# A change to a kernel

A Trainium2 kernel in Tile. Each change is traced through the code before it is run; then its result is given, and at the end why.

## The inputs

From the reference program:

~~~python
D_MODEL = 1024
BATCH = 1
SEQ = 2048
DEPTH = 1
N_GROUPS = 4
GROUP_WIDTH = D_MODEL // N_GROUPS
HEADS_PER_GROUP = 4
HEAD_DIM = GROUP_WIDTH // HEADS_PER_GROUP
DIFF_QK_DIM = HEAD_DIM // 2
D_FF = 4 * D_MODEL
CHUNK = 64
Q_BLOCK = 128
CONV_WIDTH = 4
NORM_EPS = 1e-6
IN_WIDTHS = (GROUP_WIDTH,) * 4 + (GROUP_WIDTH,) * 3 + (GROUP_WIDTH,) * 4 + (HEADS_PER_GROUP,) + (GROUP_WIDTH,) * 4 + (HEADS_PER_GROUP,) * 2
IN_COLS = 15 * GROUP_WIDTH + 3 * HEADS_PER_GROUP
kernel_name = "hybrid_parallel_groups_hgrn2_diff_fox_mlstm"
_drawn_inputs = setup_inputs
def setup_inputs(seed: int = 0) -> dict:
    key = jax.random.key(seed)
    ks = jax.random.split(key, 24)
    D, G, H, L = D_MODEL, GROUP_WIDTH, HEADS_PER_GROUP, DEPTH
    nrm = jax.random.normal
    f32 = jnp.float32
    return {
        "x": nrm(ks[0], (BATCH, SEQ, D), f32),
        "c": nrm(ks[1], (BATCH, D), f32),
        "w_ada": nrm(ks[2], (L, D, 6 * D), f32) * 0.5 * D ** -0.5,
        "b_ada": 0.01 * nrm(ks[3], (L, 6 * D), f32),
        "norm_mix_gain": 1.0 + 0.05 * nrm(ks[4], (L, D), f32),
        "norm_ff_gain": 1.0 + 0.05 * nrm(ks[5], (L, D), f32),
        "w_in": nrm(ks[6], (L, D, IN_COLS), f32) * D ** -0.5,
        "w_out": nrm(ks[7], (L, D, D), f32) * D ** -0.5,
        "hg_lb_logits": 0.5 * nrm(ks[8], (L, G), f32),
        "hg_norm_gain": 1.0 + 0.05 * nrm(ks[9], (L, HEAD_DIM), f32),
        "diff_qn_gain": 1.0 + 0.05 * nrm(ks[10], (L, DIFF_QK_DIM), f32),
        "diff_kn_gain": 1.0 + 0.05 * nrm(ks[11], (L, DIFF_QK_DIM), f32),
        "diff_lambda": 0.1 * nrm(ks[12], (L, 4, DIFF_QK_DIM), f32),
        "diff_sub_gain": 1.0 + 0.05 * nrm(ks[13], (L, HEAD_DIM), f32),
        "fox_qn_gain": 1.0 + 0.05 * nrm(ks[14], (L, HEAD_DIM), f32),
        "fox_kn_gain": 1.0 + 0.05 * nrm(ks[15], (L, HEAD_DIM), f32),
        "fox_f_bias": jnp.linspace(1.0, 4.0, H, dtype=f32)[None, :] + 0.01 * nrm(ks[16], (L, H), f32),
        "mlstm_conv": nrm(ks[17], (L, CONV_WIDTH, 2 * G), f32) * CONV_WIDTH ** -0.5,
        "mlstm_i_bias": 0.01 * nrm(ks[18], (L, H), f32),
        "mlstm_f_bias": jnp.linspace(3.0, 6.0, H, dtype=f32)[None, :] + 0.01 * nrm(ks[19], (L, H), f32),
        "w_ff1": nrm(ks[20], (L, D, D_FF), f32) * D ** -0.5,
        "w_ff2": nrm(ks[21], (L, D_FF, D), f32) * D_FF ** -0.5,
    }
def setup_inputs(seed=0):
    import zlib
    import numpy as np
    out = dict(_drawn_inputs(seed))
    spreads = {}
    factors = {'b_ada': 3.581,
     'norm_mix_gain': 4.061,
     'hg_norm_gain': 8.0,
     'diff_qn_gain': 8.0,
     'diff_kn_gain': 8.0,
     'diff_lambda': 5.894,
     'diff_sub_gain': 36.481,
     'fox_qn_gain': 21.798,
     'fox_kn_gain': 23.573,
     'mlstm_i_bias': 200.0,
     'norm_ff_gain': 8.0,
     'mlstm_conv': 3.647}
    for name, (base, spread) in spreads.items():
        noise = np.random.default_rng([zlib.crc32(name.encode()), seed]).standard_normal(out[name].shape)
        drawn = base * np.exp(spread * noise) if base else spread * noise
        out[name] = __import__('jax').numpy.asarray(drawn.astype(out[name].dtype))
    for name, factor in factors.items():
        out[name] = (out[name] * factor).astype(out[name].dtype)
    return out
~~~

## The kernel

This version passes the check below. Parts that the changes do not touch are left out, as marked.

~~~python
from collections import deque
from contextlib import ExitStack
import concourse.bass as bass
import concourse.tile as tile
from concourse import mybir
from concourse._compat import with_exitstack
from concourse.masks import make_identity
F32 = mybir.dt.float32
F32R = mybir.dt.float32r
BF16 = mybir.dt.bfloat16
U8 = mybir.dt.uint8
AF = mybir.ActivationFunctionType
ALU = mybir.AluOpType
AX = mybir.AxisListType
PSUM = bass.MemoryType.PSUM
DRAM = bass.MemoryType.DRAM
P = 128
S = 2048
D = 1024
# ... lines 20 to 22 left out
HD = 64
DQ = 32
DFF = 4096
CT = 512
NC = S // CT
TB = CT // P
# ... lines 29 to 38 left out
class Slots:
    def __init__(self, tiles, name=""):
        self.tiles = list(tiles)
        self.free_ = deque(range(len(self.tiles)))
        self.name = name
        self.low = len(self.tiles)
    def get(self):
        if not self.free_:
            raise RuntimeError(f"no slot left in {self.name}")
        i = self.free_.popleft()
        self.low = min(self.low, len(self.free_))
        return i
    def put(self, *idx):
        self.free_.extend(idx)
    def __getitem__(self, i):
        return self.tiles[i]
@with_exitstack
def hybrid_block(ctx: ExitStack, tc: tile.TileContext, a: dict, out: bass.AP, dbg: dict):
    nc = tc.nc
    cnt = [0]
    def nm(s):
        cnt[0] += 1
        return f"{s}_{cnt[0]}"
# ... lines 62 to 64 left out
    cp = ctx.enter_context(tc.tile_pool(name="const", bufs=1))
    sm = ctx.enter_context(tc.tile_pool(name="small", bufs=2))
    wp = ctx.enter_context(tc.tile_pool(name="weights", bufs=1))
    dr = ctx.enter_context(tc.tile_pool(name="scratch", bufs=1, space=DRAM))
    pp = ctx.enter_context(tc.tile_pool(name="psum", bufs=1, space=PSUM))
    ap = ctx.enter_context(tc.tile_pool(name="arena", bufs=1))
    NFA, NFB, NLS, NST, KST = dbg.get("mem", (14, 18, 15, 4, 2))
    AR = ap.tile([P, (28 + NLS) * 512], F32R, name="AR")
    LW = NFA * 512 + NFB * 520
    AF_ = ap.tile([P, max(LW + NST * KST * WCOLS, 17408)], F32, name="AF")
    hTh = AR[:, 0:4096].rearrange("p (k t) -> p k t", k=KT)
    hTl = AR[:, 4096:8192].rearrange("p (k t) -> p k t", k=KT)
    def cutup(arena, w0, n, w):
        return Slots([arena[:, w0 + i * w:w0 + (i + 1) * w] for i in range(n)])
# ... lines 79 to 83 left out
    FA = cutup(AF_, 0, NFA, CT)
    FB = cutup(AF_, NFA * 512, NFB, 520)
# ... lines 86 to 88 left out
        w = tw[0]
        tw[0] += n
        assert tw[0] <= LW
        return AF_[:p, w:w + n]
    banks = [pp.tile([P, 512], F32, name=f"bank{i}") for i in range(8)]
    rings = dbg.get("st", (2, 2, 1, 3, 0))
# ... lines 95 to 100 stand in the diff
        s.put(i)
        return s[i]
    def small(shape, tag, bufs=2, dtype=F32):
        return sm.tile(shape, dtype, tag=tag, name=nm(tag), bufs=bufs)
    ident = cp.tile([P, P], F32, name="ident")
    make_identity(nc, ident)
    identb = cp.tile([P, P], BF16, name="identb")
    nc.gpsimd.tensor_copy(identb, ident)
    ones = cp.tile([P, P], F32, name="ones")
# ... lines 110 to 112 left out
    cols = cp.tile([P, 96], F32, name="cols")
# ... lines 114 to 119 left out
    pst = ps("R")
    nc.tensor.transpose(pst[:, :64], rows1, ident[:64, :64])
    nc.vector.tensor_copy(cols[:, 0:64], pst[:, :64])
    cact = cp.tile([P, KT], F32, name="cact")
# ... lines 124 to 126 left out
    nc.vector.reciprocal(ce, ce)
    nc.vector.tensor_mul(cact, cols[:, R_C:R_C + 8], ce)
    whi = Slots([wp.tile([P, KT, WCOLS], F32R, name=f"whi{i}") for i in range(2)])
    wlo = Slots([wp.tile([P, KT, WCOLS], F32R, name=f"wlo{i}") for i in range(2)])
    def ring(s):
        i = s.get()
        s.put(i)
        return s[i]
    def soon(key):
        return tc.high_priority(dbg.get("soon", {}).get(key, 0))
    def split_w(r, h, l, e=None):
        if (e or dbg.get("hi", "act")) == "act":
            nc.scalar.activation(h, r, AF.Copy)
# ... lines 140 to 142 left out
    def load_w(pieces, n, stage=raws):
        h, l = ring(whi), ring(wlo)
        step = stage[0].shape[1] // n
        for k0 in range(0, KT, step):
            ks = slice(k0, k0 + step)
# ... lines 148 to 160 left out
    def ada_first(g):
        po = ps("S")
# ... lines 163 to 183 left out
        pm = ps("R")
# ... lines 185 to 190 left out
    def newton(o, ss, inv_n, n):
        ms = small([P, 32], "nw_ms")[:, :n]
# ... lines 193 to 200 left out
    def prep_load(c):
        xs = []
        for tb in range(TB):
# ... lines 204 to 211 left out
        for tb, pair in enumerate(xs):
# ... lines 213 to 218 left out
        for tb, pair in enumerate(xs):
# ... lines 220 to 224 left out
    x0 = prep_load(0)
# ... lines 226 to 310 left out
    bones = cp.tile([P, P], F32, name="bones")
# ... lines 312 to 319 left out
    maskn = cp.tile([P, P], BF16, name="maskn")
# ... lines 321 to 324 left out
    maskp = cp.tile([P, P], BF16, name="maskp")
    nc.gpsimd.tensor_copy(maskp, tmpm2)
    NR = H * TB
    blk = cp.tile([NR, TB], F32, name="blk")
    nc.vector.tensor_reduce(blk, ident[:NR, :NR].rearrange("p (h b) -> p b h", b=TB), AX.X, ALU.add)
    hsel = cp.tile([NR, H], F32, name="hsel")
    nc.vector.tensor_reduce(hsel, ident[:NR, :NR].rearrange("p (h b) -> p h b", b=TB), AX.X, ALU.add)
    lmask = {}
    lms = [setup_tile(P, 64) for _ in range(2)]
    lm1s = setup_tile(P, 64)
    nc.vector.memset(lm1s, 1.0)
    for m in (1, 2, 4, 8, 16):
        nb = P // (2 * m)
        t1, t2, t3 = (t.rearrange("p (b m) -> p b m", m=m) for t in (lm1s, *lms))
        nc.gpsimd.affine_select(t2, t1, pattern=[[-2 * m, nb], [0, m]], compare_op=ALU.is_ge, fill=0.0, base=0,
                                channel_multiplier=1)
        nc.gpsimd.affine_select(t3, t2, pattern=[[2 * m, nb], [0, m]], compare_op=ALU.is_ge, fill=0.0, base=m - 1,
                                channel_multiplier=-1)
        lm = cp.tile([P, 64], U8, name=f"lmask{m}")
        nc.gpsimd.tensor_copy(lm, lms[1])
        lmask[m] = lm
    def positions():
        for c in range(NC):
            pi_, pr = FA[0][0:1, :].bitcast(mybir.dt.int32), FA[1 + c % 2][0:1, :]
            nc.gpsimd.iota(pi_, pattern=[[1, CT]], base=c * CT, channel_multiplier=0)
            nc.vector.tensor_copy(pr, pi_)
            for u in range(2):
                nc.sync.dma_start(kD_d[c][u][384:388, :].rearrange("(o g) t -> o g t", o=1),
                                  pr.unsqueeze(1).broadcast_to([1, H, CT]))
# ... lines 354 to 356 left out
        for h in range(H):
            nc.vector.memset(slr[:, h * 1024:(h + 1) * 1024], SLOPES[h])
        for c in range(NC):
            for u in range(2):
                nc.sync.dma_start(qB_d[c][u][P:P + 4, :].rearrange("(o g) t -> o (g t)", o=1), negr)
# ... lines 362 to 371 stand in the diff
        nc.vector.memset(fsum, 0.0)
        mprev = small([P, H], "mprev", 3)
        nc.vector.memset(mprev, 0.0)
        mstate = [mprev]
        gz = [None] * NC
        def store_y(k, c, src, scale=None):
            hi, lo = ring(KS), ring(KS)
            if scale is None:
                nc.scalar.activation(hi, src, AF.Copy)
                nc.vector.tensor_sub(lo, src, f32(hi))
            else:
                nc.scalar.activation(hi, src, AF.Copy, scale=scale)
# ... lines 384 to 386 left out
            if "yT" in dbg:
                nc.sync.dma_start(dbg["yT"][k * P:(k + 1) * P, c * CT:(c + 1) * CT], f32(hi))
        def dense_cm(W, j):
            h, l = W
            o = ps("D")
# ... lines 392 to 397 left out
        def dense_tm(W, tb, n, hT=(hTh, hTl)):
            h, l = W
            hTh, hTl = hT
            o = ps("D")
            t = slice(tb * P, (tb + 1) * P)
# ... lines 403 to 417 left out
        def logsig(o, x, n):
            e = small([P, n], f"lsg{n}")
# ... lines 420 to 423 left out
        def tok(i, w):
            return FB[i][:, :TB * w].rearrange("p (b w) -> p b w", w=w)
        def rotate(xs, k, pt):
            o = ps(pt)
            for tb in range(TB):
                nc.tensor.transpose(o[:, tb * P:(tb + 1) * P], FB[xs[tb][k // 4]][:, (k % 4) * P:(k % 4 + 1) * P], ident)
            return o
        def modulate(o, hi, lo, g, sh):
            f = FB.get()
            with soon("b"):
                nc.scalar.activation(FB[f][:, :512], o, AF.Identity, scale=g, bias=sh)
            nc.vector.tensor_copy(hi, FB[f][:, :512])
            nc.gpsimd.tensor_tensor(lo, FB[f][:, :512], f32(hi), ALU.subtract)
# ... lines 437 to 443 stand in the diff
            for pair in xs:
                FB.put(*pair)
            for u in range(2):
                us = slice(u * 4, u * 4 + 4)
                nc.sync.dma_start(hh_d[c][:, us], f32(hTh[:, us]))
                nc.sync.dma_start(hl_d[c][:, us], f32(hTl[:, us]))
        def dense_norm(c0, gw, st):
# ... lines 451 to 453 left out
            st["ss"] = ss = small([P, TB, ng], f"qss{gw}")
            for tb in range(TB):
                o = dense_tm(W, tb, G)
                zz = FB[z[tb // 2]][:, (tb % 2) * G:(tb % 2 + 1) * G]
                with soon("b"):
                    nc.scalar.activation(zz, o[:, :G], AF.Copy)
                sq = FB.get()
                nc.scalar.activation(FB[sq][:, :G], zz, AF.Square)
                nc.vector.tensor_reduce(ss[:, tb, :], FB[sq][:, :G].rearrange("p (g w) -> p g w", w=gw), AX.X, ALU.add)
                FB.put(sq)
                yield
        def normed(st, gw, each):
# ... lines 466 to 468 left out
            r = small([P, TB, ng], f"qrs{gw}")
            newton(r.rearrange("p t g -> p (t g)"), ss.rearrange("p t g -> p (t g)"), 1.0 / gw, TB * ng)
            for u in range(2):
                g = slice(u * hg, (u + 1) * hg)
                zr = FB.get()
                for i in range(2):
                    zz = FB[z[i]][:, :CT].rearrange("p (b g w) -> p b g w", b=2, w=gw)[:, :, g, :]
                    nc.gpsimd.tensor_tensor(FB[zr][:, i * G:(i + 1) * G].rearrange("p (b w g) -> p b g w", b=2, w=gw), zz,
                                            r[:, 2 * i:2 * i + 2, g].unsqueeze(3).broadcast_to([P, 2, hg, gw]), ALU.mult)
                yield
                o = ps("R")
                for tb in range(TB):
                    nc.tensor.transpose(o[:, tb * P:(tb + 1) * P], tok(zr, P)[:, tb], ident)
                each(u, o)
                FB.put(zr)
                yield
            FB.put(*z)
        def split(o, gain):
            hi, lo = ring(KS), ring(KS)
            with soon("b"):
                nc.scalar.activation(hi, o, AF.Copy, scale=gain)
# ... lines 490 to 507 left out
        def load_head(c, srcs):
            res = []
# ... lines 510 to 528 left out
                o = ps("S")
# ... lines 530 to 551 left out
        def inverse(zc):
# ... lines 553 to 560 left out
            res = []
# ... lines 562 to 569 left out
        def pv(pls, J, kv, vi, oT, h):
            po = ps("O")
            nsb = 2 * J + 2
            for m in range(nsb // 2):
                last = m == nsb // 2 - 1
                o = ps("T")
                for u in range(2):
                    sb = 2 * m + u
                    for tb in range(2):
                        if last and u == 1 and tb == 0:
                            continue
                        e, _ = pls[tb][sb // 4]
# ... lines 582 to 609 left out
        def fox_rot(c, dk, st):
            def each(u, o):
                hi, lo = split(o, col(R_FK) if dk else gfq)
                A, B = (kA_d, kB_d) if dk else (qA_d, qB_d)
# ... lines 614 to 627 left out
            o = ps("R")
# ... lines 629 to 650 left out
        def fox_attn(c):
            oT = [FA.get(), FA.get()]
            zc = small([P, H * TB], "att_zc", 3)
            for h in range(H):
# ... lines 655 to 659 left out
                for j2 in range(2):
                    J = 2 * c + j2
                    pls = []
                    for tb in range(2):
                        t = slice((2 * j2 + tb) * P, (2 * j2 + tb + 1) * P)
# ... lines 665 to 667 left out
                        pls.append(scores(mm, 2 * J + tb, zc[:, zi:zi + 1]))
                        yield
                    yield from pv(pls, J, kv, 2, oT, h)
                    for pl in pls:
                        FA.put(*[e for e, _ in pl])
                    yield
                QS.put(*q)
                for row in kv:
                    LS.put(*row)
            for j, rz in enumerate(inverse(zc)):
                sg = FA.get()
                nc.sync.dma_start(FA[sg], sg_d[c][j])
                nc.gpsimd.tensor_tensor(FA[oT[j]], FA[oT[j]], FA[sg], ALU.mult)
                FA.put(sg)
                nc.vector.tensor_tensor(FA[oT[j]], FA[oT[j]], rz, ALU.mult)
                store_y(4 + j, c, FA[oT[j]])
            FA.put(*oT)
        def diff_rot(c, dk, st):
            def each(u, o):
                hi, lo = split(o, col(R_DK) if dk else gdq)
                d = (kD_d if dk else qD_d)[c][u]
                for i, part in enumerate((hi, hi, lo) if dk else (hi, lo, hi)):
                    nc.sync.dma_start(d[i * P:(i + 1) * P], part)
            yield from normed(st, DQ, each)
        def diff_attn(c):
            oT = [FA.get(), FA.get()]
            zc = small([P, H * TB], "att_zc", 3)
            for h in range(H):
# ... lines 696 to 700 left out
                for j2 in range(2):
                    J = 2 * c + j2
                    pls = []
                    for tb in range(2):
                        t = slice((2 * j2 + tb) * P, (2 * j2 + tb + 1) * P)
                        zi = h * TB + 2 * j2 + tb
                        two, z = [], (zc[:, zi:zi + 1], small([P, 1], "att_z1", 4))
                        for m in range(2):
                            mm = [(QS[q[m]][0:97, t], lambda p, m=m: LS[kv[p][m]][0:97])]
                            two.append(scores(mm, 2 * J + tb, z[m]))
                            yield
# ... lines 712 to 721 stand in the diff
                    for pl in pls:
                        FA.put(*[e for e, _ in pl])
                    yield
                QS.put(*q)
                for row in kv:
                    LS.put(*row)
            for j, rz in enumerate(inverse(zc)):
                x = FA[oT[j]]
                nc.vector.tensor_tensor(x, x, rz, ALU.mult)
                sq = FA.get()
                r = FA[sq]
                nc.scalar.activation(r, x, AF.Square)
                o = ps("T")
                nc.tensor.matmul(o, bones, r, start=True, stop=True)
                nc.vector.tensor_scalar(r, o, 1.0 / HD, EPS, ALU.mult, ALU.add)
                nc.scalar.activation(r, r, AF.Ln)
                nc.scalar.activation(r, r, AF.Exp, scale=-0.5)
                nc.vector.scalar_tensor_tensor(x, x, gsub, r, ALU.mult, ALU.mult)
# ... lines 740 to 749 stand in the diff
                for e in range(2):
                    rw = slice(e * HD, (e + 1) * HD)
                    rhs = FB[r][rw, rt]
                    if m:
# ... lines 754 to 759 stand in the diff
        def mlstm_gates(c):
            g = gz[c]
            lx = small([P, TB, 4], "mlx")
            nc.vector.tensor_copy(lx, g[:, :, 8:12])
            lf = small([P, TB * 4], "mlf")
            logsig(lf, lx.rearrange("p t h -> p (t h)"), TB * 4)
            o = ps("R")
            nc.tensor.matmul(o[:, :16], triu, lf, start=True, stop=True)
            bm = small([P, 32], "mbm")
            nc.vector.tensor_copy(bm[:, 0:16], o[:, :16])
            v = small([P, TB, 4], "mv")
            nc.vector.tensor_sub(v, g[:, :, 4:8], bm[:, 0:16].rearrange("p (t h) -> p t h", h=4))
            o = ps("R")
# ... lines 773 to 777 left out
            o = ps("R")
            nc.tensor.transpose(o[:, :16], cmr, ident[:16, :16])
            FB.put(f)
            nc.vector.tensor_copy(bm[:, 16:32], o[:, :16])
            o = ps("R")
            nc.tensor.matmul(o[:, :32], elast, bm, start=True, stop=True)
            lst = small([P, 32], "mlst")
            nc.vector.tensor_copy(lst, o[:, :32])
            gt = small([P, TB, 4], "m_g")
            gl = small([P, TB, 4], "m_gl")
            ex = small([P, 4, TB, 4], "m_ex")
            for tb in range(TB):
                s4 = slice(tb * 4, tb * 4 + 4)
                c4 = slice(16 + tb * 4, 16 + tb * 4 + 4)
# ... lines 792 to 794 left out
                mn = small([P, H], "mprev", 3)
# ... lines 796 to 802 left out
            wx = small([P, 4, TB, 4], "m_wx")
            nc.scalar.activation(wx, ex, AF.Exp)
            return v, gt, wx
        def mlstm_dense(c, j, st):
            W = win2(O_MQ + j * P, O_MK + j * P)
            st["x"] = []
            for blk in range(2):
# ... lines 810 to 814 left out
                with soon("b"):
                    nc.scalar.activation(xe[:, 3:3 + CT], o, AF.Copy)
                nc.vector.tensor_copy(halo[:, r, :], xe[:, CT:CT + 3])
                st["x"].append(xi)
                yield
            W = win2(O_MV + j * P, O_MO + j * P)
            vv, og = st["vo"] = FB.get(), FB.get()
            for tb in range(TB):
                o = dense_tm(W, tb, G)
                d = tok(vv, 130)[:, tb].rearrange("p (h w) -> p h w", w=65)
                with soon("b"):
                    nc.scalar.activation(d[:, :, 0:HD], o[:, :P].rearrange("p (h w) -> p h w", w=HD), AF.Copy)
                    nc.gpsimd.memset(d[:, :, HD:HD + 1], 1.0)
                    nc.vector.tensor_copy(tok(og, P)[:, tb], o[:, P:G])
                yield
        def mlstm(c, j, st):
            if j == 0:
                gates_of[c] = mlstm_gates(c)
            v, gt, wx = gates_of[c]
            hs = slice(2 * j, 2 * j + 2)
            vv, og = st["vo"]
            qk = []
            for blk in range(2):
# ... lines 838 to 843 left out
                for t in range(1, 4):
                    nc.vector.scalar_tensor_tensor(y, xe[:, t:t + CT], col(R_CV + 4 * t + r), y, ALU.mult, ALU.add)
                s = FB[si][:, :CT]
                sigmoid(s, y)
                if blk == 0:
                    nc.vector.scalar_tensor_tensor(y, y, HD ** -0.5, s, ALU.mult, ALU.mult)
                else:
                    nc.gpsimd.tensor_tensor(y, y, s, ALU.mult)
                FB.put(xi, si)
                qk.append(yi)
                yield
            q, kc = qk
            kt = FB.get()
            o = ps("R")
# ... lines 858 to 864 stand in the diff
                dg, dd = FB.get(), FB.get()
                nc.gpsimd.tensor_tensor(FB[dg][:, :512].rearrange("p (b h t) -> p b h t", h=2, t=P),
                                        ident.unsqueeze(1).unsqueeze(1).broadcast_to([P, 2, 2, P]),
                                        gt[:, 2 * t2:2 * t2 + 2, hs].unsqueeze(3).broadcast_to([P, 2, 2, P]), ALU.mult)
                po = ps("R")
                nc.tensor.matmul(po, ones, FB[dg][:, :512], start=True, stop=False)
                nc.tensor.matmul(po, identb, maskp.unsqueeze(1).broadcast_to([P, H, P]), start=False, stop=True)
                for i, tb in enumerate(tbs):
                    for e in range(2):
                        cs = slice((2 * i + e) * P, (2 * i + e + 1) * P)
# ... lines 875 to 920 stand in the diff
            store_y(6 + j, c, o)
            FB.put(q, kc, kt, vv, og, hT)
            yield
        def hgrn_dense(c, j, st):
            W = win2(O_HF + j * P, O_HQ + j * P)
            st["fq"] = []
            for blk in range(2):
                o = dense_cm(W, blk)
                st["fq"].append(FB.get())
                with soon("b"):
                    nc.scalar.activation(FB[st["fq"][blk]][:, :CT], o, AF.Copy)
                yield
            W = win2(O_HI + j * P, O_HG + j * P)
            vv, gg = st["vg"] = FB.get(), FB.get()
            for tb in range(TB):
                o = dense_tm(W, tb, G)
                with soon("b"):
                    nc.scalar.activation(tok(vv, P)[:, tb], o[:, :P], AF.Copy)
                    nc.vector.tensor_copy(tok(gg, P)[:, tb], o[:, P:G])
                yield
        def hgrn(c, j, st):
            f_, qq = st["fq"]
            vv, gg = st["vg"]
            kk, t_, bb = FB.get(), FB.get(), FB.get()
            f, e, t, l = FB[f_][:, :CT], FB[kk][:, :CT], FB[t_][:, :CT], FB[bb][:, :CT]
# ... lines 946 to 952 left out
            nc.vector.tensor_scalar(e, e, nomlb[:, j:j + 1], omlb[:, j:j + 1], ALU.mult, ALU.add)
            for tb in range(TB):
                cs = slice(tb * P, (tb + 1) * P)
                nc.vector.tensor_tensor_scan(l[:, cs], ones, t[:, cs], 0.0, ALU.mult, ALU.add)
            FB.put(t_, f_)
# ... lines 958 to 960 left out
            FB.put(gs)
            yield
            dec = small([P, TB], "h_dec")
            qe, kd, kt = FB.get(), FB.get(), FB.get()
            nc.scalar.activation(FB[qe][:, :CT], FB[bb][:, :CT], AF.Exp)
            nc.vector.tensor_copy(dec, tok(qe, P)[:, :, P - 1])
            nc.gpsimd.tensor_mul(FB[qe][:, :CT], FB[qe][:, :CT], FB[qq][:, :CT])
            nc.gpsimd.tensor_tensor(tok(kd, P), tok(bb, P)[:, :, P - 1:P].broadcast_to([P, TB, P]), tok(bb, P),
                                    ALU.subtract)
            nc.scalar.activation(FB[kd][:, :CT], FB[kd][:, :CT], AF.Exp)
            nc.gpsimd.tensor_mul(FB[kd][:, :CT], FB[kd][:, :CT], FB[kk][:, :CT])
            o = ps("R")
            for tb in range(TB):
                nc.tensor.transpose(o[:, tb * P:(tb + 1) * P], FB[kd][:, tb * P:(tb + 1) * P], ident)
            nc.scalar.activation(FB[kt][:, :CT], o, AF.Copy)
# ... lines 976 to 985 stand in the diff
                    x = FB[i][:, :CT].rearrange(how, w=2, m=m, b=nb)
                    return x[:, 0], x[:, 1]
                x = FB.get()
                xl, xr = halves(x, lay)
                bl_, br_ = halves(bb)
                r = bl_[:, :, :, m - 1:m].broadcast_to([P, TB, nb, m])
                nc.gpsimd.tensor_tensor(xl, r, bl_, ALU.subtract)
                nc.gpsimd.tensor_tensor(xr, br_, r, ALU.subtract)
# ... lines 994 to 1040 stand in the diff
            nc.gpsimd.tensor_tensor(ov, ov, r.unsqueeze(2).broadcast_to([P, TB * 2, HD]), ALU.mult)
            nc.gpsimd.tensor_tensor(FB[oo][:, :CT], FB[oo][:, :CT], FB[gg][:, :CT], ALU.mult)
            o = ps("R")
            for tb in range(TB):
                nc.tensor.transpose(o[:, tb * P:(tb + 1) * P], tok(oo, P)[:, tb], ident)
            store_y(j, c, o, scale=col(R_HG))
            FB.put(kk, bb, qq, vv, gg, qe, kt, oo, *at)
            yield
        gate1 = []
        def gate_rows(s, dst):
            for u in range(2):
                dg = FB.get()
                o = ps("R")
# ... lines 1054 to 1057 left out
                nc.scalar.activation(dst[u], o, AF.Copy)
                FB.put(dg)
        def w_out_dense(c, st, u):
# ... lines 1061 to 1072 left out
            xs = [FB.get() for _ in range(TB)]
            st["x"].append(xs)
            for tb in range(TB):
                t0 = c * CT + tb * P
                nc.sync.dma_start(FB[xs[tb]][:, :512], a["x"][0, t0:t0 + P, u * 512:(u + 1) * 512])
            for n in range(2):
                W = load_w([(0, a["w_out"][0][:, u * 512 + n * G:u * 512 + (n + 1) * G])], G)
                ns = slice(n * G, (n + 1) * G)
                for tb in range(TB):
                    o = dense_tm(W, tb, G, st["h"])
                    f = FB.get()
                    with soon("b"):
                        nc.vector.tensor_tensor(FB[f][:, :G], o[:, :G], FB[gate1[u]][:, ns], ALU.mult)
                    x = FB[xs[tb]][:, ns]
                    nc.gpsimd.tensor_add(x, x, FB[f][:, :G])
                    FB.put(f)
                    if n == 1:
                        nc.sync.dma_start(x1_d[c * TB + tb][:, u * 512:(u + 1) * 512], FB[xs[tb]][:, :512])
                    yield
        def second_norm(c, st):
            xs = list(zip(*st["x"]))
# ... lines 1094 to 1109 left out
        def weave(*gens):
            gens = [[g, n, 0.0] for g, n in gens if g is not None]
# ... lines 1112 to 1123 left out
        def with_ada(gen, n):
            for i, _ in enumerate(gen):
                if 2 <= i < 2 + n:
                    b = next(ada_blocks, None)
                    if b is not None:
                        f = [FB.get() for _ in range(3)]
                        ada(b, FB[f[0]][:, :G], [FB[q][:, :512] for q in f[1:]])
                        FB.put(*f)
                yield
        ada_blocks = iter(range(8, 24))
        left = []
        def strand_b():
            rest = None
            xs = x0
            for c in range(NC):
                yield from weave((prep(c, xs), 4), (rest, 4))
# ... lines 1140 to 1142 left out
                yield from dense_norm(O_FK, HD, fk)
                yield from weave((fox_values(c), 4), (fox_rot(c, True, fk), 4))
                yield from weave((dense_norm(O_FQ, HD, fq), 4), (forget(c), 2))
# ... lines 1146 to 1149 left out
                if c + 1 < NC:
                    xs = prep_load(c + 1)
                yield from dense_norm(O_DQ, DQ, dq)
                if c + 1 < NC:
                    prep_norm(xs)
                rest = then(diff_rot(c, False, dq), lambda c=c: qkv_done[c].__setitem__(1, True))
            w, nrest = 0, 4
            for c in range(NC):
                for u in range(4):
                    us = slice(u * 2, u * 2 + 2)
                    nc.sync.dma_start(f32(hTh[:, us]), hh_d[c][:, us])
                    nc.sync.dma_start(f32(hTl[:, us]), hl_d[c][:, us])
                for dense, tail, j in ((mlstm_dense, mlstm, 0), (mlstm_dense, mlstm, 1), (hgrn_dense, hgrn, 0),
# ... lines 1163 to 1169 stand in the diff
                    st = {}
                    yield from weave((w_out_dense(w, st, 0), 8), (rest, nrest))
                    yield from w_out_dense(w, st, 1)
                    rest, nrest = second_norm(w, st), 9
                    w += 1
            left.append((rest, st["h"][0] is hTh))
# ... lines 1176 to 1186 left out
        cost = {"a": dbg.get("ratio", 1.0), "b": 1.0}
        while live:
            s = min(live, key=lambda q: done[q])
            try:
                if dbg.get("pri") == s:
                    with tc.high_priority(dbg.get("prio")):
# ... lines 1193 to 1203 left out
        lows = {"FA": FA.low, "FB": FB.low, "LS": LS.low, "steps": done}
    if dbg.get("stop") == "mix":
        return lows
    HT = S // 2
    HB = HT // P
    rest, low = left[0]
# ... lines 1210 to 1214 left out
    rr = Slots([AR[:, 16384 + 1024 * i:16384 + 1024 * (i + 1)].rearrange("p (j t) -> p j t", j=2) for i in range(4)])
    rf = Slots([AF_[:, 512 * i:512 * (i + 1)] for i in range(4)])
    gate2 = AF_[:, 2048:3072]
    stage = Slots([AF_[:, 3072 + 1024 * i:4096 + 1024 * i] for i in range(3)])
    X = Slots([AF_[:, 6144 + 1024 * i:7168 + 1024 * i] for i in range(3)])
    acc = AF_[:, 9216:9216 + HB * D].rearrange("p (t n) -> p t n", n=D)
# ... lines 1221 to 1250 left out
        for tb in range(TB):
# ... lines 1252 to 1314 left out
~~~

## The check

Each version is built for the chip and then run in the instruction-level simulator with its race detector on. The run must end, and the outputs must be finite and agree with the reference within bounds. A version can fail by a data race, a semaphore race, a deadlock, NaN or inf, wrong values, a read of memory that it has not written, or a refusal by the build. The simulator fills memory that was never written with NaN and refuses most reads of bytes that still belong to an earlier tile. Tile gives a tile its slot at its first write; tiles of one tag take their slots in the order in which the code first writes them, while other ready work may be reordered; a deadlock over slots is found when the kernel is built. The race detector takes semaphore waits and drains, with what follows from them, as order. Queue order serves between TensorE's matmuls and transposes, except in the row-tile case below; on another engine it does not order a compute instruction's write after an earlier compute instruction's read, whatever the distance. It also counts as data races, when nothing orders them, two engines on one PSUM bank and 32-partition quadrant, reads included; two matmuls from different row tiles of one tiling mode into one bank and quadrant; and two Pool instructions in which different Q7 cores both read or both write the same 16 partitions, the cores being counted from each operand's start partition. A wait on an engine's compute instruction covers its earlier compute instructions. Most reads of SBUF or PSUM bytes last written under another tensor's name are refused, padding included.

## Change 1, to the kernel above

~~~diff
--- before.py
+++ after.py
@@ -95,6 +95,7 @@
     psl = {}
     for tag, n, b in zip("STODR", rings, (sum(rings[:i]) for i in range(5))):
         psl[tag] = Slots(banks[b:b + n]) if n else psl["D"]
+    psl["O"] = Slots([b[:, i * 256:(i + 1) * 256] for b in psl["O"].tiles for i in range(2)])
     def ps(tag):
         s = psl[tag]
         i = s.get()
@@ -362,10 +363,12 @@
                 nc.sync.dma_start(qD_d[c][u][384:388, :].rearrange("(o g) t -> o (g t)", o=1),
                                   slr[:, u * 2048:(u + 1) * 2048])
     if True:
-        Cst = cp.tile([P, 2, 2, 65], F32, name="Cst")
-        nc.vector.memset(Cst, 0.0)
-        Hst = cp.tile([P, 2, 2, HD], F32, name="Hst")
-        nc.vector.memset(Hst, 0.0)
+        cst, hst = [], []
+        for j in range(2):
+            cst.append(small([P, 65], f"cst{j}"))
+            hst.append(small([P, HD], f"hst{j}"))
+            nc.vector.memset(cst[j], 0.0)
+            nc.vector.memset(hst[j], 0.0)
         halo = cp.tile([P, 4, 3], F32, name="halo")
         nc.vector.memset(halo, 0.0)
         fsum = cp.tile([H, 1], F32, name="fsum")
@@ -437,7 +440,7 @@
             FB.put(f)
         def prep(c, xs):
             for k in range(KT):
-                o = rotate(xs, k, "R" if c else "".join(t * n for t, n in zip("RDSTO", rings[4:] + rings[3:4] + rings[:3]))[k])
+                o = rotate(xs, k, "R" if c else "DDDSSTTD"[k])
                 modulate(o, hTh[:, k, :], hTl[:, k, :], A1[:, k:k + 1], mod[:, k:k + 1])
                 if k % 2 == 1:
                     yield
@@ -712,10 +715,9 @@
                         ro = small([P, 1], "att_ro", 4)
                         nc.vector.reciprocal(ro, z[1])
                         nc.vector.tensor_scalar(ro, ro, z[0], nlam, ALU.mult, ALU.mult)
-                        for i, ((e0, w), (e1, _)) in enumerate(zip(*two)):
-                            eng = nc.gpsimd if i in dbg.get("pc", ()) else nc.vector
-                            eng.scalar_tensor_tensor(FA[e0][:, :w], FA[e1][:, :w], ro, FA[e0][:, :w], ALU.mult,
-                                                           ALU.add)
+                        for (e0, w), (e1, _) in zip(*two):
+                            x0, x1 = FA[e0][:, :w], FA[e1][:, :w]
+                            nc.vector.scalar_tensor_tensor(x0, x1, ro, x0, ALU.mult, ALU.add)
                             FA.put(e1)
                         pls.append(two[0])
                     yield from pv(pls, J, kv, 2, oT, h)
@@ -740,10 +742,9 @@
                 FA.put(sq)
                 store_y(2 + j, c, x)
             FA.put(*oT)
-        def pair_scores(l, r, tbs, half=None, m=None):
+        def pair_scores(l, r, tbs, banks, half=None, m=None):
             n = half or P
             w = 64 if m else n
-            banks = [ps("R"), ps("R")]
             for i, tb in enumerate(tbs):
                 t0 = tb * P
                 lt, rt = (slice(t0, t0 + P),) * 2 if half is None else (slice(t0, t0 + half), slice(t0 + half, t0 + P))
@@ -754,6 +755,23 @@
                         rhs = rhs.rearrange("p (b w m) -> p w b m", w=2, m=m)[:, 1]
                     nc.tensor.matmul(banks[e][:n, i * w:(i + 1) * w], FB[l][rw, lt], rhs, start=True, stop=True)
             return [b[:n, :len(tbs) * w].rearrange("p (b t) -> p b t", t=w) for b in banks]
+        def new_state(state, pc, w, dec):
+            sl = FB.get()
+            res = [state[0]]
+            for tb in range(TB):
+                new = FB[sl][:, tb * w:(tb + 1) * w] if tb < TB - 1 else small([P, w], state[1])
+                nc.vector.scalar_tensor_tensor(new, res[tb], dec[:, tb:tb + 1], pc[:, tb * w:(tb + 1) * w], ALU.mult,
+                                               ALU.add)
+                res.append(new)
+            return res, sl
+        def outer(l, r, w):
+            pc = ps("R")
+            for tb in range(TB):
+                for e in range(2):
+                    b = e * HD
+                    nc.tensor.matmul(pc[b:b + HD, tb * w:(tb + 1) * w], FB[l][:, tb * P + b:tb * P + b + HD], r(tb)[:, e],
+                                     start=True, stop=True)
+            return pc
         def win2(c0, c1):
             return load_w([(0, w_in[:, c0:c0 + P]), (P, w_in[:, c1:c1 + P])], G)
         gates_of = {}
@@ -858,7 +876,17 @@
             for tb in range(TB):
                 nc.tensor.transpose(o[:, tb * P:(tb + 1) * P], FB[kc][:, tb * P:(tb + 1) * P], ident)
             nc.scalar.activation(FB[kt][:, :CT], o, AF.Copy)
+            kw = FB[kt][:, :CT].rearrange("p (b h w) -> p b h w", h=2, w=HD)
+            nc.gpsimd.tensor_tensor(kw, kw, wx[:, 2, :, hs].unsqueeze(3).broadcast_to([P, TB, 2, HD]), ALU.mult)
+            dec = small([P, TB], "m_dec")
+            for e in range(2):
+                nc.vector.tensor_copy(dec[e * HD:(e + 1) * HD], wx[e * HD:(e + 1) * HD, 1, :, 2 * j + e])
+            def vd(tb):
+                return tok(vv, 130)[:, tb].rearrange("p (h w) -> p h w", w=65)
+            S, sl = new_state((cst[j], f"cst{j}"), outer(kt, vd, 65), 65, dec)
+            cst[j] = S[TB]
             sigmoid(FB[og][:, :CT], FB[og][:, :CT])
+            yield
             hT = FB.get()
             for t2 in range(2):
                 tbs = (2 * t2, 2 * t2 + 1)
@@ -875,46 +903,38 @@
                         nc.scalar.activation(FB[dd][:, cs], po[:, cs], AF.Exp, scale=-1.0,
                                              bias=v[:, tb, 2 * j + e:2 * j + e + 1])
                 FB.put(dg)
-                pe = pair_scores(kc, q, tbs)
+                pe = pair_scores(kc, q, tbs, [ps("R"), ps("R")])
                 for e in range(2):
                     dv = FB[dd][:, :512].rearrange("p (b h t) -> p h b t", h=2, t=P)[:, e]
                     nc.vector.tensor_tensor(dv, pe[e], dv, ALU.mult)
                 yield
+                b2 = slice(2 * t2, 2 * t2 + 2)
+                po = [ps("R")[:, :260].rearrange("p (u b w) -> p u b w", u=2, w=65) for _ in range(2)]
                 for i, tb in enumerate(tbs):
                     t = slice(tb * P, (tb + 1) * P)
-                    vd = tok(vv, 130)[:, tb]
-                    pn = ps("R")
                     for e in range(2):
-                        nc.tensor.matmul(pn[:, e * 65:(e + 1) * 65], FB[dd][:, (2 * i + e) * P:(2 * i + e + 1) * P],
-                                         vd[:, e * 65:(e + 1) * 65], start=True, stop=True)
-                    nc.tensor.matmul(pn[:, 256:386], FB[q][:, t], Cst[:, j].rearrange("p e w -> p (e w)"), start=True,
-                                     stop=True)
-                    kw_ = FB.get()
-                    kw = FB[kw_][:, 0:P].rearrange("p (h w) -> p h w", w=HD)
-                    nd = FB[kw_][:, P:P + 130].rearrange("p (h w) -> p h w", w=65)
-                    nc.gpsimd.tensor_tensor(kw, FB[kt][:, t].rearrange("p (h w) -> p h w", w=HD),
-                                            wx[:, 2, tb, hs].unsqueeze(2).broadcast_to([P, 2, HD]), ALU.mult)
-                    nc.vector.tensor_tensor(nd, pn[:, 256:386].rearrange("p (h w) -> p h w", w=65),
-                                            wx[:, 0, tb, hs].unsqueeze(2).broadcast_to([P, 2, 65]), ALU.mult)
-                    nc.vector.tensor_add(nd, pn[:, 0:130].rearrange("p (h w) -> p h w", w=65), nd)
-                    dn = small([P, 2], "m_dn")
-                    nc.vector.scalar_tensor_tensor(dn, nd[:, :, 64], -1.0, nd[:, :, 64], ALU.mult, ALU.max)
-                    nc.vector.tensor_max(dn, dn, wx[:, 3, tb, hs])
-                    nc.vector.reciprocal(dn, dn)
-                    hv = tok(hT, P)[:, tb]
-                    nc.gpsimd.tensor_tensor(hv.rearrange("p (h w) -> p h w", w=HD), nd[:, :, 0:HD],
-                                            dn.unsqueeze(2).broadcast_to([P, 2, HD]), ALU.mult)
-                    nc.gpsimd.tensor_tensor(hv, hv, tok(og, P)[:, tb], ALU.mult)
-                    pc = ps("R")
-                    nc.tensor.matmul(pc[:, 0:130], kw.rearrange("p h w -> p (h w)"), vd, start=True, stop=True)
-                    for e in range(2):
-                        b = e * HD
-                        cs = Cst[b:b + HD, j, e, :]
-                        nc.vector.scalar_tensor_tensor(cs, cs, wx[b:b + HD, 1, tb, 2 * j + e:2 * j + e + 1],
-                                                       pc[b:b + HD, e * 65:(e + 1) * 65], ALU.mult, ALU.add)
-                    FB.put(kw_)
-                    yield
-                FB.put(dd)
+                        nc.tensor.matmul(po[e][:, 0, i], FB[dd][:, (2 * i + e) * P:(2 * i + e + 1) * P], vd(tb)[:, e],
+                                         start=True, stop=True)
+                        rw = slice(e * HD, (e + 1) * HD)
+                        nc.tensor.matmul(po[e][:, 1, i], FB[q][rw, t], S[tb][rw], start=True, stop=True)
+                nd_ = FB.get()
+                nd = FB[nd_][:, 0:260].rearrange("p (b h w) -> p b h w", h=2, w=65)
+                for e in range(2):
+                    ne = nd[:, :, e]
+                    nc.vector.tensor_tensor(ne, po[e][:, 1], wx[:, 0, b2, 2 * j + e].unsqueeze(2).broadcast_to([P, 2, 65]),
+                                            ALU.mult)
+                    nc.vector.tensor_add(ne, po[e][:, 0], ne)
+                dn = small([P, 2, 2], "m_dn")
+                nc.vector.scalar_tensor_tensor(dn, nd[:, :, :, 64], -1.0, nd[:, :, :, 64], ALU.mult, ALU.max)
+                nc.vector.tensor_max(dn, dn, wx[:, 3, b2, hs])
+                nc.vector.reciprocal(dn, dn)
+                hv = tok(hT, P)[:, b2]
+                nc.gpsimd.tensor_tensor(hv.rearrange("p b (h w) -> p b h w", w=HD), nd[:, :, :, 0:HD],
+                                        dn.unsqueeze(3).broadcast_to([P, 2, 2, HD]), ALU.mult)
+                nc.gpsimd.tensor_tensor(hv, hv, tok(og, P)[:, b2], ALU.mult)
+                FB.put(nd_, dd)
+                yield
+            FB.put(sl)
             o = ps("R")
             for tb in range(TB):
                 nc.tensor.transpose(o[:, tb * P:(tb + 1) * P], tok(hT, P)[:, tb], ident)
@@ -976,10 +996,10 @@
             FB.put(kd)
             yield
             at = [FB.get(), FB.get()]
-            pe = pair_scores(kk, qq, range(TB))
+            pe = pair_scores(kk, qq, range(TB), [ps("R"), ps("R")])
             for e in range(2):
                 nc.vector.tensor_tensor(tok(at[e], P), pe[e], ident.unsqueeze(1).broadcast_to([P, TB, P]), ALU.mult)
-            for m in (1, 2, 4, 8, 16, 32, 64):
+            def level(m):
                 nb = P // (2 * m)
                 lay = "p (c w b m) -> p w c b m" if m == 32 else "p (c b w m) -> p w c b m"
                 def halves(i, how="p (c b w m) -> p w c b m"):
@@ -994,47 +1014,51 @@
                 nc.scalar.activation(FB[x][:, :CT], FB[x][:, :CT], AF.Exp)
                 nc.vector.tensor_tensor(xl, xl, halves(kk)[0], ALU.mult)
                 nc.vector.tensor_tensor(xr, xr, halves(qq)[1], ALU.mult)
-                pe = pair_scores(x, x, range(TB), 64) if m >= 32 else pair_scores(x, x, range(TB), m=m)
-                for e in range(2):
-                    A = tok(at[e], P)
-                    if m == 64:
-                        nc.scalar.activation(A[0:64, :, 64:128], pe[e], AF.Copy)
-                    elif m == 32:
-                        nc.scalar.activation(A[0:32, :, 32:64], pe[e][0:32, :, 0:32], AF.Copy)
-                        nc.scalar.activation(A[64:96, :, 96:128], pe[e][32:64, :, 32:64], AF.Copy)
-                    else:
-                        with soon("b"):
-                            nc.vector.copy_predicated(A.rearrange("p c (b w m) -> p w c b m", w=2, m=m)[:, 1],
-                                                      lmask[m].rearrange("p (b m) -> p b m", m=m).unsqueeze(1).broadcast_to([P, TB, nb, m]),
-                                                      pe[e].rearrange("p c (b m) -> p c b m", m=m))
-                FB.put(x)
-                yield
+                return x
+            for ms in ((1, 2), (4, 8), (16, 32), (64,)):
+                xs = [level(m) for m in ms]
+                two = [ps("R"), ps("R")]
+                pes = [pair_scores(x, x, range(TB), [b[:, i * 256:(i + 1) * 256] for b in two], *((64, None) if m >= 32 else (None, m)))
+                       for i, (m, x) in enumerate(zip(ms, xs))]
+                for m, pe in zip(ms, pes):
+                    for e in range(2):
+                        A = tok(at[e], P)
+                        if m == 64:
+                            nc.scalar.activation(A[0:64, :, 64:128], pe[e], AF.Copy)
+                        elif m == 32:
+                            nc.scalar.activation(A[0:32, :, 32:64], pe[e][0:32, :, 0:32], AF.Copy)
+                            nc.scalar.activation(A[64:96, :, 96:128], pe[e][32:64, :, 32:64], AF.Copy)
+                        else:
+                            nb = P // (2 * m)
+                            with soon("b"):
+                                nc.vector.copy_predicated(
+                                    A.rearrange("p c (b w m) -> p w c b m", w=2, m=m)[:, 1],
+                                    lmask[m].rearrange("p (b m) -> p b m", m=m).unsqueeze(1).broadcast_to([P, TB, nb, m]),
+                                    pe[e].rearrange("p c (b m) -> p c b m", m=m))
+                FB.put(*xs)
+                yield
+            def vt(tb):
+                return tok(vv, P)[:, tb].rearrange("p (h w) -> p h w", w=HD)
+            S, sl = new_state((hst[j], f"hst{j}"), outer(kt, vt, HD), HD, dec)
+            hst[j] = S[TB]
+            yield
             oo = FB.get()
             ss = small([P, TB, 2], "h_ss")
-            held = psl["D"].get()
-            o = psl["D"][held]
+            o = [ps("R")[:, :256].rearrange("p (b w) -> p b w", w=HD) for _ in range(2)]
             for tb in range(TB):
                 t = slice(tb * P, (tb + 1) * P)
-                vt = tok(vv, P)[:, tb]
-                nc.tensor.matmul(o[:, t], FB[qe][:, t], Hst[:, j].rearrange("p e w -> p (e w)"), start=True, stop=False)
                 for e in range(2):
-                    nc.tensor.matmul(o[:, tb * P + e * HD:tb * P + (e + 1) * HD], FB[at[e]][:, t],
-                                     vt[:, e * HD:(e + 1) * HD], start=False, stop=(e == 1))
-                pc = ps("R")
-                nc.tensor.matmul(pc[:, 0:P], FB[kt][:, t], vt, start=True, stop=True)
-                for e in range(2):
-                    b = e * HD
-                    hs = Hst[b:b + HD, j, e, :]
-                    nc.vector.scalar_tensor_tensor(hs, hs, dec[b:b + HD, tb:tb + 1], pc[b:b + HD, b:b + HD], ALU.mult,
-                                                   ALU.add)
-                yield
+                    rw = slice(e * HD, (e + 1) * HD)
+                    nc.tensor.matmul(o[e][:, tb], FB[qe][rw, t], S[tb][rw], start=True, stop=False)
+                    nc.tensor.matmul(o[e][:, tb], FB[at[e]][:, t], vt(tb)[:, e], start=False, stop=True)
+            FB.put(sl)
             sq = FB.get()
-            nc.scalar.activation(FB[sq][:, :CT], o, AF.Square)
+            for e in range(2):
+                nc.scalar.activation(tok(sq, P)[:, :, e * HD:(e + 1) * HD], o[e], AF.Square)
+                nc.scalar.activation(tok(oo, P)[:, :, e * HD:(e + 1) * HD], o[e], AF.Copy)
             nc.vector.tensor_reduce(ss.rearrange("p t h -> p (t h)"), FB[sq][:, :CT].rearrange("p (g w) -> p g w", w=HD),
                                     AX.X, ALU.add)
             FB.put(sq)
-            nc.scalar.activation(FB[oo][:, :CT], o, AF.Copy)
-            psl["D"].put(held)
             r = small([P, TB * 2], "h_rs")
             newton(r, ss.rearrange("p t h -> p (t h)"), 1.0 / HD, TB * 2)
             ov = FB[oo][:, :CT].rearrange("p (g w) -> p g w", w=HD)
@@ -1163,7 +1187,7 @@
                                        (hgrn_dense, hgrn, 1)):
                     st = {}
                     yield from weave((dense(c, j, st), 6), (rest, nrest))
-                    rest, nrest = with_ada(tail(c, j, st), 2), 11 if tail is mlstm else 15
+                    rest, nrest = with_ada(tail(c, j, st), 2), 8 if tail is mlstm else 8
                 while w < attn_done[0] and w < c or c == NC - 1 and w < NC:
                     while attn_done[0] <= w:
                         yield "wait"
~~~

### Trace

1. Hunks in diff order.
 - `psl["O"]` becomes 256-column halves of its bank.
 - `Cst`/`Hst` become rotating `small` tiles `cst{j}` [P,65] and `hst{j}` [P,64], bufs 2.
 - `prep` names its tags `"DDDSSTTD"`.
 - `diff_attn`: Vector-only combine, locals `x0, x1`.
 - `pair_scores` takes its banks as an argument.
 - `new_state` and `outer` are new: state chain in an FB slot, outer products in one R bank.
 - `mlstm`: scaled keys in place, tag `m_dec`, states first, two row blocks per PSUM pair.
 - `hgrn`: levels in pairs, states first, two output banks, no held D slot.
 - `weave` weights 11/15 become 8/8.

2. Ring numbers. `rings` (2,2,1,3,0): S = banks 0-1, T = 2-3, O = 4, D = 5-7, and R has n=0, so it shares D's three slots. The old string gives R×0, D×3, S×2, T×2, O: `DDDSSTTO`. The new one replaces the O, now 256 wide, with D, so `rotate`'s writes up to column 512 stay in a full bank. k=7 reuses bank 5 after k=0's reader; Tile sees the one tile and waits.

3. O halves. `pv` takes `po = ps("O")`; a J spans two 128-row blocks, 256 columns, if the hidden lines use it so (582 to 609 are left out). Does a `start` in half 1 destroy half 0? The Trainium skill's PSUM page says that first_mm clears bits over the whole bank, not data. `yield from pv(...)` ends one group before the next J starts, so half 0's group is closed and its data survives. With the former single slot, woven groups would already have overlapped. TensorE writing one half while another engine reads the other: both are slices of `bank4`, whose same-bank accesses by two engines Tile orders.

4. `x0` in `diff_attn`: does it hide `x0 = prep_load(0)`? The assignment is local to `diff_attn`; `strand_b` reads the outer name. Closed. The operand order, out = e1·ro + e0, is unchanged.

5. State tiles. `cst0`: the initial tile takes slot 0 by `memset`. Chunk 0: `new_state` writes tb 0..2 at FB columns 0, 65, 130 (195 of 520), and tb 3 into a new tile, slot 1. Matmuls then read `S[0]` (slot 0) to `S[3]`. Chunk 1's last state needs slot 0: its readers, chunk 0's scan step and matmuls, are earlier in program order and do not wait on it. Chunk 3 repeats this with slot 1. No cycle. `S[tb]` is the state before block tb, as the old update-after-use gave.

6. `outer`. `pc[b:b+HD, tb*w:...]`: K=128, M=64, partition start 0 or 64. Widths 4·65=260 and 4·64=256 fit. All 128 partitions of those columns are written before `new_state` reads `pc`. Every matmul is start/stop, so clearing bits hurts nothing. Only `pc` is in PSUM in the Vector operation: one PSUM tensor input, legal.

7. Decay. `m_dec` rows 0:64 get `wx[0:64,1,:,2j]`, rows 64:128 get head 2j+1: the old per-partition scalars. `h_dec` was already [P,TB]. The old block-diagonal states had zeros off the diagonal, so contracting only `rw` rows is the same product. `kw` scales `kt` by `wx[:,2,:,hs]`, shape [P,4,2], as before per block; its only later reader is `outer`.

8. `mlstm` output. t2=0: the gate-bias bank is a, `pair_scores` gets b, c, then `po` gets a, b after their readers. `po[e][:,0,i]` is K=128, `po[e][:,1,i]` is K=64 on rows `rw`. Do two row tiles of one mode share a bank? Bank e sees only row tile e of the 64-row mode, plus full-array matmuls, another mode. The check's rule names different row tiles of one mode. In `nd`, [2,2,65] = 260 columns; `ne` selects head e and is written for both heads before `dn`. t2=1 works on blocks 2, 3 through `b2`. `hv` covers both blocks. `vd`, `dn` and `wx[:,3,b2,hs]` shapes agree.

9. `hgrn` levels. First trip (1,2): banks a, b; m=1 at columns 0:256, m=2 at 256:512; 4 blocks × 64 = 256. Trip (16,32): m=16 writes 128 rows, m=32 writes 64 rows (half=64), and the arguments `(64, None)` or `(None, m)` land on `half, m`. Last (64,): one half used. Every bank e again has only row tile e. When a bank changes from e=0 to e=1 on the next trip, the reads in between stand between the two writes. In (16,32), Vector reads half 0 and ScalarE half 1 of one bank: would reads collide? Tile serializes same-bank pairs of two engines within a tensor, reads included by its wording. `nb` is recomputed outside `level`, since the inner one is local.

10. `hgrn` output. Per tb and e: K=64 `start=True`, then K=128 `start=False` onto the same 64 columns. The next tb's `start` clears the bank's bits, but tb's group has closed, and e=0, e=1 have separate banks. The order needed is TensorE queue order, and the modes differ, so the row-tile exception does not name the pair. `Square` and `Copy` are both ScalarE; their interleaved writes fill all 512 columns of `sq` and `oo` before `tensor_reduce`.

11. FB slots, 18. `mlstm` peak: q, kc, kt, vv, og, sl, hT, dg, dd = 9. With the next dense's 4 that is 13. At i=3, 8 are held, plus 3 from `with_ada`, plus 4: 15. If `gate1` holds 2: 17. `hgrn` holds kk, bb, qq, vv, gg, qe, kt, two `at` = 9; with two levels 11, the old `oo`+`sq` peak. At i=2, 9+3+4+2 = 18, same as before. With `sl` and `oo`: 11, and `sl` is freed before `sq`. FB does not run out on the printed lines.

12. Weights: mlstm yields 2+1+4+1 = 8; hgrn 2+4+1+1 = 8. They match. No R bank is held across a yield: each is consumed before it. Dropping `held` only returns a D slot.

13. SBUF: Cst 1040 B and Hst 1024 B go; two tags of 2·260 and two of 2·256 give the same 2064 B; `m_dec` and the larger `m_dn` add some tens of bytes before padding. Negligible.

14. Weighing: no fault was found. The riskiest new accesses are the 256-column O halves, where a `start` clears the bank's bits, closed by `yield from pv(...)` as one group at a time, and the mixed K=64/K=128 groups, closed by one bank per e. Hidden users of `ps("O")` wider than 256 remain possible. The forecast is a pass.

Verdict before the run: it passes the check (chance of passing: 77 in 100).

### Result

The version passed the check.

## Why change 1 passed

A near version failed with a data race:

~~~text
PsumBankConflict: PSUM bank conflict (core 0): PE WRITE(bank7_82) and the earlier PE WRITE(bank7_82) both use PSUM bank 7, partitions 0-31, and nothing orders them: the earlier instruction is PE instruction #4291 and engine PE is only synchronized with PE instructions through #4261. PSUM collision: two Tensor Engine matmuls from different row tiles (stationary operands at SBUF partitions 0 and 64, tiling mode 64x128) write the same PSUM bank quadrant (partitions 0-127 and 0-127) without ordering. The PE array runs different row tiles of one tiling mode concurrently; on trn2 this is NRT error 1004 (PSUM_COLLISION) at 4 or more fp32 columns per matmul and silently wrong sums at 1-2 columns.
[cut]
~~~

From that version to this one:

~~~diff
--- before.py
+++ after.py
@@ -910,16 +910,19 @@
                 yield
                 b2 = slice(2 * t2, 2 * t2 + 2)
-                pn, pq = (ps("R")[:, :260].rearrange("p (b h w) -> p b h w", h=2, w=65) for _ in range(2))
+                po = [ps("R")[:, :260].rearrange("p (u b w) -> p u b w", u=2, w=65) for _ in range(2)]
                 for i, tb in enumerate(tbs):
                     t = slice(tb * P, (tb + 1) * P)
                     for e in range(2):
-                        nc.tensor.matmul(pn[:, i, e], FB[dd][:, (2 * i + e) * P:(2 * i + e + 1) * P], vd(tb)[:, e],
+                        nc.tensor.matmul(po[e][:, 0, i], FB[dd][:, (2 * i + e) * P:(2 * i + e + 1) * P], vd(tb)[:, e],
                                          start=True, stop=True)
                         rw = slice(e * HD, (e + 1) * HD)
-                        nc.tensor.matmul(pq[:, i, e], FB[q][rw, t], S[tb][rw], start=True, stop=True)
+                        nc.tensor.matmul(po[e][:, 1, i], FB[q][rw, t], S[tb][rw], start=True, stop=True)
                 nd_ = FB.get()
                 nd = FB[nd_][:, 0:260].rearrange("p (b h w) -> p b h w", h=2, w=65)
-                nc.vector.tensor_tensor(nd, pq, wx[:, 0, b2, hs].unsqueeze(3).broadcast_to([P, 2, 2, 65]), ALU.mult)
-                nc.vector.tensor_add(nd, pn, nd)
+                for e in range(2):
+                    ne = nd[:, :, e]
+                    nc.vector.tensor_tensor(ne, po[e][:, 1], wx[:, 0, b2, 2 * j + e].unsqueeze(2).broadcast_to([P, 2, 65]),
+                                            ALU.mult)
+                    nc.vector.tensor_add(ne, po[e][:, 0], ne)
                 dn = small([P, 2, 2], "m_dn")
                 nc.vector.scalar_tensor_tensor(dn, nd[:, :, :, 64], -1.0, nd[:, :, :, 64], ALU.mult, ALU.max)
@@ -1042,19 +1045,19 @@
             oo = FB.get()
             ss = small([P, TB, 2], "h_ss")
-            o = ps("R")
+            o = [ps("R")[:, :256].rearrange("p (b w) -> p b w", w=HD) for _ in range(2)]
             for tb in range(TB):
                 t = slice(tb * P, (tb + 1) * P)
                 for e in range(2):
-                    oe = o[:, tb * P + e * HD:tb * P + (e + 1) * HD]
                     rw = slice(e * HD, (e + 1) * HD)
-                    nc.tensor.matmul(oe, FB[qe][rw, t], S[tb][rw], start=True, stop=False)
-                    nc.tensor.matmul(oe, FB[at[e]][:, t], vt(tb)[:, e], start=False, stop=True)
+                    nc.tensor.matmul(o[e][:, tb], FB[qe][rw, t], S[tb][rw], start=True, stop=False)
+                    nc.tensor.matmul(o[e][:, tb], FB[at[e]][:, t], vt(tb)[:, e], start=False, stop=True)
             FB.put(sl)
             sq = FB.get()
-            nc.scalar.activation(FB[sq][:, :CT], o, AF.Square)
+            for e in range(2):
+                nc.scalar.activation(tok(sq, P)[:, :, e * HD:(e + 1) * HD], o[e], AF.Square)
+                nc.scalar.activation(tok(oo, P)[:, :, e * HD:(e + 1) * HD], o[e], AF.Copy)
             nc.vector.tensor_reduce(ss.rearrange("p t h -> p (t h)"), FB[sq][:, :CT].rearrange("p (g w) -> p g w", w=HD),
                                     AX.X, ALU.add)
             FB.put(sq)
-            nc.scalar.activation(FB[oo][:, :CT], o, AF.Copy)
             r = small([P, TB * 2], "h_rs")
             newton(r, ss.rearrange("p t h -> p (t h)"), 1.0 / HD, TB * 2)
~~~

It could most easily have broken where 64-row contractions from head 0 (partitions 0-63) and head 1 (64-127) produce one result. `FB[q][rw, t]` and `FB[qe][rw, t]` start at partitions 0 and 64, so they are different row tiles of one mode. In this version each head has its own bank: `po[e][:, 1, i]` in `mlstm`, `o[e][:, tb]` in `hgrn`.

The near version put both heads into one bank, through `pq[:, i, e]` and through `oe` in the single `o = ps("R")`. Its message reports two PE writes to bank 7 with stationary operands at partitions 0 and 64, mode 64x128, outputs on partitions 0-127. Both printed places match that description; the message does not name which. Full-array matmuls stood between the two writes there and did not count as order.

The deciding rule comes from the message and the Trainium skill's PSUM page: two matmuls from different row tiles of one mode may not write one bank and quadrant unordered. When a ring bank later passes from one head to the other, Vector or ScalarE reads and dependent matmuls stand between. `pair_scores` already kept one bank per head.

On a chip. No chip run of this version is shown, and a pass in the simulator leaves that open.

The trace in hindsight. Steps 8 and 10 decided it: separate banks for e=0 and e=1.

Step 5, "Chunk 3 repeats this with slot 1", is false: with the initial tile in slot 0, chunks 0 to 3 end in slots 1, 0, 1, 0, so chunk 3 uses slot 0.

Step 8, "Bank e sees only row tile e", is false on its own walk: bank b takes `pair_scores` head 0, then `po[1]`, head 1. The Vector read of `pe[0]` into `dd`, which the following matmuls use, orders the two. That walk is itself unsupported: a `yield` stands between `pair_scores` and `po`, and woven dense code can take slots there from the ring that R shares with D, so "`po` gets a, b" need not hold. For the same reason "bank 5" in step 2 is not shown: `pst = ps("R")` had already turned that ring.

Step 3 rests on left-out `pv` lines and guesses that woven groups would already have overlapped. Steps 11 and 12 rest partly on left-out lines. The pass settles the FB slots, and the O halves in the simulator only.

To carry over. When a contraction over 128 rows is split into 64-row matmuls of one tiling mode at partitions 0 and 64, check that the two row tiles write different PSUM banks or quadrants, or that a wait or an explicit drain separates them; in this checker a full-array matmul between them was not order.
